# Four transformer layers of two mixer types over 256 tokens

A Trainium2 kernel in Tile, and a series of changes to it. Each change is traced through the code, then its result is given.

The kernel keeps the residual of 256 tokens in two [128, 1024] tiles, `x_res`, and runs two layers of block 1 (windowed attention with sinks, a pooling mixer, a gated FFN) and two of block 2 (latent attention, gated linear attention, retention, a convolution-gated FFN). The weights of `token_product` and `wide_product` arrive by DMA from the sync queue into `wraw`. ScalarE and VectorE split them into `F32R` high and low parts, and `mm3` accumulates three TensorE products of those parts in PSUM. `token_product` runs token half 1 `LAG = 3` chunks behind half 0, so each split chunk in the five `wsp` slots serves both halves and its callbacks evacuate each finished accumulator. Much of the scratch is carved by `arena` from four `big` tiles that later hold the FFN gates, and Tile derives all semaphores from the tile accesses.

## The inputs

The reference program's inputs, by name, type and shape:

~~~text
x: float32 [1, 256, 1024]
c: float32 [1, 1024]
positions: int32 [1, 256]
ada_w: float32 [2, 1024, 6144]
ada_b: float32 [2, 6144]
w_in: float32 [2, 1024, 1280]
b_in: float32 [2, 1280]
sinks: float32 [2, 8]
pool_w: float32 [2, 4, 128, 128]
pool_scale: float32 [2, 512]
w_out: float32 [2, 1024, 1024]
w_gate: float32 [2, 1024, 2816]
w_up: float32 [2, 1024, 2816]
w_down: float32 [2, 2816, 1024]
g_pre_mix: float32 [2, 1024]
g_post_mix: float32 [2, 1024]
g_pre_ffn: float32 [2, 1024]
g_post_ffn: float32 [2, 1024]
attn_norm_2: float32 [2, 1024]
w_in_2: float32 [2, 1024, 2256]
mla_q_norm_2: float32 [2, 384]
mla_w_uq_2: float32 [2, 384, 768]
mla_kv_norm_2: float32 [2, 256]
mla_w_ukv_2: float32 [2, 256, 1024]
mla_out_norm_2: float32 [2, 512]
gla_w_gate_2: float32 [2, 16, 128]
gla_b_gate_2: float32 [2, 128]
gla_out_norm_2: float32 [2, 256]
ret_out_norm_2: float32 [2, 256]
w_out_2: float32 [2, 1024, 1024]
ffn_norm_2: float32 [2, 1024]
ffn_w_up_2: float32 [2, 1024, 5632]
ffn_conv_w_2: float32 [2, 3, 2816]
ffn_conv_b_2: float32 [2, 2816]
ffn_w_down_2: float32 [2, 2816, 1024]
final_norm_2: float32 [1024]
~~~

## The kernel

This version passes the check below.

~~~python
from contextlib import ExitStack
import numpy as np
import concourse.bass as bass
import concourse.tile as tile
from concourse import mybir
from concourse._compat import with_exitstack
F32 = mybir.dt.float32
F32R = mybir.dt.float32r
BF16 = mybir.dt.bfloat16
I32 = mybir.dt.int32
AF = mybir.ActivationFunctionType
ALU = mybir.AluOpType
P = 128
D = 1024
KD = 8
DFF = 2816
NC = DFF // P
EPS = 1e-6
NEG = -1e30
LEVELS = (64, 32, 16, 8, 4, 2, 1)
RAW_BUFS = 5
HI_BUFS = 5
CH = 1024
LAG = 3
def _const_arrays():
    i = np.arange(P)
    out = {}
    out["ident"] = np.eye(P, dtype=np.float32)
    bands = np.zeros((3, 4, P, P), np.float64)
    for g, w in enumerate((2, 4, 8, 16)):
        for t in range(2):
            tok = i + P * t
            cnt = np.minimum(tok + 1, w)
            for which, src in ((t, tok[:, None]),) + (((2, i[:, None]),) if t else ()):
                inside = (src <= tok[None]) & (src > tok[None] - w)
                bands[which, g] = inside / cnt[None] - (src == tok[None])
    out["bands"] = np.ascontiguousarray(bands.transpose(2, 0, 1, 3)).astype(np.float32)
    lower = np.where(i[None, :] <= i[:, None], 0.0, NEG)
    prev = np.where(i[None, :] > i[:, None], 0.0, NEG)
    out["masks"] = np.concatenate([prev, lower], 1).astype(np.float32)
    inv = 500000.0 ** (-np.arange(0, 16, 2) / 16.0)
    out["invf"] = np.tile(inv.astype(np.float32), (P, 2))
    def rope(dim):
        f = (10000.0 ** (-np.arange(0, dim, 2) / dim)).astype(np.float32)
        ang = np.arange(2 * P, dtype=np.float32)[:, None] * f[None]
        c, s = np.cos(ang.astype(np.float64)), np.sin(ang.astype(np.float64))
        return np.concatenate([c, c], 1), np.concatenate([-s, s], 1)
    c64, s64 = rope(64)
    c32, s32 = rope(32)
    out["rope_t"] = np.concatenate(
        [np.concatenate([c64.T, c64.T], 0), np.concatenate([s64.T, s64.T], 0)], 1
    ).astype(np.float32)
    tok = np.concatenate([c64, s64, c32, s32], 1).reshape(2, P, 192)
    out["rope_k"] = np.ascontiguousarray(tok.transpose(1, 0, 2)).astype(np.float32)
    gam = 1.0 - 2.0 ** (-5.0 - np.arange(4))
    diff = i[None, :] - i[:, None]
    dec = np.zeros((P, 2, 4, P))
    for h in range(4):
        dec[:, 0, h] = np.where(diff >= 0, gam[h] ** np.maximum(diff, 0), 0.0)
        dec[:, 1, h] = gam[h] ** (diff + P)
    out["decay"] = (dec * 32.0 ** -0.5).astype(np.float32)
    tm = np.zeros((P, 9, P))
    lm = np.zeros((P, 8, P), np.int32)
    for n, s in enumerate(LEVELS):
        upper = (i & s) != 0
        start = (i // s) * s
        end = start + s
        r = i[:, None]
        tm[:, n] = np.where(
            upper[None], (r >= start[None]) & (r <= i[None]), (r > i[None]) & (r < end[None])
        )
        x = i[:, None] ^ i[None, :]
        lm[:, n] = (x >= s) & (x < 2 * s) & (diff > 0)
    lm[:, 7] = np.eye(P)
    tm[:, 7] = i[:, None] > i[None]
    tm[:, 8] = i[:, None] <= i[None]
    out["tmat"] = (tm / 16.0).astype(np.float32)
    out["lmask"] = lm
    return out
@with_exitstack
def two_blocks_kernel(ctx: ExitStack, tc: tile.TileContext, I: dict, out: bass.AP):
    nc = tc.nc
    act, dve, pool_e, pe, sp = nc.scalar, nc.vector, nc.gpsimd, nc.tensor, nc.sync
    cpool = ctx.enter_context(tc.tile_pool(name="cpool", bufs=1))
    wraw = ctx.enter_context(tc.tile_pool(name="wraw", bufs=RAW_BUFS))
    wsp = ctx.enter_context(tc.tile_pool(name="wsp", bufs=HI_BUFS))
    work = ctx.enter_context(tc.tile_pool(name="work", bufs=2))
    accp = ctx.enter_context(tc.tile_pool(name="accp", bufs=4, space=bass.MemoryType.PSUM))
    psp = ctx.enter_context(tc.tile_pool(name="psp", bufs=4, space=bass.MemoryType.PSUM))
    def acc_tile():
        return accp.tile([P, 512], F32, tag="acc", name="acc")
    def ps_tile():
        return psp.tile([P, 512], F32, tag="ps", name="ps")
    def stt(out, in0, scalar, in1, op0, op1):
        dve.scalar_tensor_tensor(out=out, in0=in0, scalar=scalar, in1=in1, op0=op0, op1=op1)
    def tt(out, in0, in1, op, eng=None):
        (eng or dve).tensor_tensor(out=out, in0=in0, in1=in1, op=op)
    def copy_act(out, in_, scale=1.0):
        act.activation(out=out, in_=in_, func=AF.Copy, scale=scale)
    def hi_lo(hi, lo, src):
        copy_act(hi, src)
        tt(lo, src, hi.bitcast(F32), ALU.subtract)
    def bcast(ap1d, n):
        return ap1d.rearrange("(o n) -> o n", o=1).to_broadcast([P, n])
    ident = cpool.tile([P, P], F32, name="ident")
    sp.dma_start(out=ident, in_=I["ident"])
    x_res = [cpool.tile([P, D], F32, name=f"x{t}") for t in range(2)]
    rows = cpool.tile([20, P], F32, name="rows")
    sp.dma_start(out=rows[0:8], in_=I["c"].rearrange("o (k p) -> (o k) p", p=P))
    sp.dma_start(out=rows[8:16], in_=I["pool_scale"].rearrange("l (k p) -> (l k) p", p=P))
    posi = cpool.tile([2, P], I32, name="posi")
    sp.dma_start(out=posi, in_=I["positions"].rearrange("o (t p) -> (o t) p", p=P))
    for t in range(2):
        sp.dma_start(out=x_res[t], in_=I["x"][0, t * P:(t + 1) * P, :])
    mhalf = cpool.tile([P, 8], F32, name="mhalf")
    pool_e.memset(mhalf, -0.5)
    ones = cpool.tile([P, P], F32, name="ones")
    pool_e.memset(ones, 1.0)
    NH = NC // 2
    def g_tiles():
        return [cpool.tile([P, NH * 256], F32R, tag=f"big{n}", name="g").rearrange("p (c t) -> p c t", t=256)
                for n in range(4)]
    def g_at(g, c):
        n = 2 * (c // NH)
        return g[n][:, c % NH, :], g[n + 1][:, c % NH, :]
    xT_hi = cpool.tile([P, 2, KD, P], F32R, name="xT_hi")
    xT_lo = cpool.tile([P, 2, KD, P], F32R, name="xT_lo")
    def arena():
        parts = [cpool.tile([P, NH * 256], F32, tag=f"big{n}", name="arena") for n in range(4)]
        used = [0] * 4
        def take(*shape):
            n = int(np.prod(shape))
            w = next(i for i in range(4) if used[i] + n <= NH * 256)
            v = parts[w][:, used[w]:used[w] + n]
            used[w] += n
            if len(shape) == 2:
                v = v.rearrange("p (a b) -> p a b", b=shape[1])
            elif len(shape) == 3:
                v = v.rearrange("p (a b c) -> p a b c", b=shape[1], c=shape[2])
            return v
        return take
    def load_raw(src, a, n):
        raw = wraw.tile([P, CH], F32, tag="raw", name="raw")
        r = raw[:, :a * n].rearrange("p (a n) -> p a n", n=n)
        sp.dma_start(out=r, in_=src)
        return raw, r
    def load_split(src, a, n):
        raw, _ = load_raw(src, a, n)
        hi = wsp.tile([P, CH], F32R, tag="whi", name="whi")
        lo = wsp.tile([P, CH], F32R, tag="wlo", name="wlo")
        hi_lo(hi[:, :a * n], lo[:, :a * n], raw[:, :a * n])
        v = lambda t: t[:, :a * n].rearrange("p (a n) -> p a n", n=n)
        return v(hi), v(lo)
    def mm3(ps, xh, xl, wh, wl, first, last):
        pe.matmul(ps, lhsT=xh, rhs=wh, start=first, stop=False)
        pe.matmul(ps, lhsT=xh, rhs=wl, start=False, stop=False)
        pe.matmul(ps, lhsT=xl, rhs=wh, start=False, stop=last)
    def token_product(chunks, operand, done):
        ps = {}
        held = {}
        n = len(chunks)
        for step in range(n + LAG):
            for t, j in ((0, step), (1, step - LAG)):
                if not 0 <= j < n:
                    continue
                src, a, width, items = chunks[j]
                if t == 0:
                    held[j] = load_split(src, a, width)
                wh, wl = held[j]
                for idx, c0, c1, kt, key, first, last in items:
                    if first:
                        ps[t, key] = acc_tile()
                    xh, xl = operand(t, kt)
                    mm3(ps[t, key][:, :c1 - c0], xh, xl, wh[:, idx, c0:c1], wl[:, idx, c0:c1], first, last)
                    if last:
                        done(t, key, ps[t, key])
                if t == 1:
                    held.pop(j)
    def row_chunks(w, order):
        order = list(order)
        out_chunks = []
        for j, k in enumerate(order):
            items = [(0, half * 512, half * 512 + 512, k, half, j == 0, j == len(order) - 1) for half in range(2)]
            out_chunks.append((w[k * P:(k + 1) * P, :].rearrange("(k p) n -> p k n", p=P), 1, D, items))
        return out_chunks
    def col_chunks(w, blocks):
        out_chunks = []
        for key, c0, c1 in blocks:
            n = c1 - c0
            per = 4 if n <= 256 else 2
            for k0 in range(0, KD, per):
                src = w[k0 * P:(k0 + per) * P, c0:c1].rearrange("(k p) n -> p k n", p=P)
                items = [(k, 0, n, k0 + k, key, k0 + k == 0, k0 + k == KD - 1) for k in range(per)]
                out_chunks.append((src, per, n, items))
        return out_chunks
    x_operand = lambda t, kt: (xT_hi[:, t, kt, :], xT_lo[:, t, kt, :])
    def g_operand(g):
        return lambda t, kt: tuple(a[:, t * P:(t + 1) * P] for a in g_at(g, kt))
    def square_sum(src, n, acc):
        sq = work.tile([P, 512], BF16, tag="sq", name="sq", bufs=1)
        act.activation(out=sq[:, :n], in_=src, func=AF.Square, accum_out=acc)
    def rstd_of(parts, n, tag="rs"):
        ss = work.tile([P, 2], F32, tag=tag + "s", name="ss")
        for h, src in enumerate(parts):
            square_sum(src, src.shape[-1], ss[:, h:h + 1])
        ve = work.tile([P, 1], F32, tag=tag + "v", name="ve")
        if len(parts) == 2:
            tt(ve, ss[:, 0:1], ss[:, 1:2], ALU.add)
            dve.tensor_scalar(out=ve, in0=ve, scalar1=1.0 / n, scalar2=EPS, op0=ALU.mult, op1=ALU.add)
        else:
            dve.tensor_scalar(out=ve, in0=ss[:, 0:1], scalar1=1.0 / n, scalar2=EPS, op0=ALU.mult, op1=ALU.add)
        r = work.tile([P, 1], F32, tag=tag + "r", name="rs")
        tt(r, ve, mhalf[:, 0:1], ALU.pow, pool_e)
        return r
    def head_rstd(sq, heads, d):
        ss = work.tile([P, 8], F32, tag="hss", name="hss")
        dve.tensor_reduce(out=ss[:, :heads], in_=sq, axis=mybir.AxisListType.X, op=ALU.add)
        dve.tensor_scalar(out=ss[:, :heads], in0=ss[:, :heads], scalar1=1.0 / d, scalar2=EPS,
                          op0=ALU.mult, op1=ALU.add)
        r = work.tile([P, 8], F32, tag="hrs", name="hrs")
        tt(r[:, :heads], ss[:, :heads], mhalf[:, :heads], ALU.pow, pool_e)
        return r[:, :heads]
    def to_xT(t, k0, src):
        ps = ps_tile()
        n = src.shape[-1] // P
        for k in range(n):
            pe.transpose(ps[:, k * P:(k + 1) * P], src[:, k * P:(k + 1) * P], ident)
        v = ps[:, :n * P].rearrange("p (k q) -> p k q", q=P)
        hi_lo(xT_hi[:, t, k0:k0 + n, :], xT_lo[:, t, k0:k0 + n, :], v)
    def norm_in(t, gain, shift=None):
        x = x_res[t]
        r = rstd_of([x[:, :512], x[:, 512:]], D)
        for h in range(2):
            s = slice(h * 512, h * 512 + 512)
            y = work.tile([P, 512], F32, tag="hn", name="hn")
            stt(y, x[:, s], r, gain[:, s], ALU.mult, ALU.mult)
            if shift is not None:
                tt(y, y, shift[:, s], ALU.add)
            to_xT(t, 4 * h, y)
    ps = ps_tile()
    pe.transpose(ps[:, :16], rows[:16, :], ident[:16, :16])
    colT = cpool.tile([P, 16], F32, name="colT")
    act.activation(out=colT[:, :8], in_=ps[:, :8], func=AF.Silu)
    dve.tensor_copy(colT[:, 8:16], ps[:, 8:16])
    masks = cpool.tile([P, 256], BF16, name="masks")
    identb = cpool.tile([P, P], BF16, name="identb")
    dve.tensor_copy(identb, ident)
    b1 = ExitStack()
    b1p = b1.enter_context(tc.tile_pool(name="b1p", bufs=1))
    mask_f = b1p.tile([P, 256], F32, name="mask_f")
    sp.dma_start(out=mask_f, in_=I["masks"])
    dve.tensor_copy(masks, mask_f)
    bands = b1p.tile([P, 3, 4, P], F32, name="bands")
    cs = b1p.tile([P, 2, 16], F32, name="cs")
    sn = b1p.tile([P, 2, 16], F32, name="sn")
    def block1_tables():
        sp.dma_start(out=bands, in_=I["bands"])
        invf = b1p.tile([P, 2, 8], F32, name="invf")
        sp.dma_start(out=invf, in_=I["invf"].rearrange("p (t f) -> p t f", t=2))
        posf = b1p.tile([2, P], F32, name="posf")
        dve.tensor_copy(posf, posi)
        ps = ps_tile()
        pe.transpose(ps[:, :2], posf, ident[:2, :2])
        pos = b1p.tile([P, 2], F32, name="pos")
        dve.tensor_copy(pos, ps[:, :2])
        W = b1p.tile([P, 6, 16], F32, name="ropew")
        ang, n, nh, nl, c, m = (W[:, j] for j in range(6))
        for t in range(2):
            dve.tensor_scalar(out=ang[:, 8 * t:8 * t + 8], in0=invf[:, t], scalar1=pos[:, t:t + 1],
                              scalar2=None, op0=ALU.mult)
        magic = 1.5 * 2.0 ** 23
        dve.tensor_scalar(out=n, in0=ang, scalar1=float(1 / (2 * np.pi)), scalar2=magic, op0=ALU.mult, op1=ALU.add)
        dve.tensor_scalar(out=n, in0=n, scalar1=magic, scalar2=None, op0=ALU.subtract)
        coarse = magic * 2.0 ** 11
        dve.tensor_scalar(out=nh, in0=n, scalar1=coarse, scalar2=None, op0=ALU.add)
        dve.tensor_scalar(out=nh, in0=nh, scalar1=coarse, scalar2=None, op0=ALU.subtract)
        tt(nl, n, nh, ALU.subtract)
        rest = 2 * np.pi
        for bits in (9, 21, 33, 45):
            part = np.floor(rest * 2.0 ** bits) / 2.0 ** bits
            rest -= part
            for piece in (nh, nl):
                stt(ang, piece, float(-part), ang, ALU.mult, ALU.add)
        pi = float(np.float32(3.1415925))
        dve.tensor_scalar(out=ang, in0=ang, scalar1=pi, scalar2=-pi, op0=ALU.min, op1=ALU.max)
        dve.tensor_scalar(out=c, in0=ang, scalar1=float(np.pi / 2), scalar2=None, op0=ALU.add)
        dve.tensor_scalar(out=m, in0=c, scalar1=pi, scalar2=float(-2 * np.pi), op0=ALU.is_gt, op1=ALU.mult)
        tt(c, c, m, ALU.add)
        dve.tensor_scalar(out=c, in0=c, scalar1=pi, scalar2=-pi, op0=ALU.min, op1=ALU.max)
        v = lambda a: a.rearrange("p (t f) -> p t f", t=2)
        act.activation(out=sn[:, :, 8:16], in_=v(ang), func=AF.Sin)
        act.activation(out=cs[:, :, 0:8], in_=v(c), func=AF.Sin)
        dve.tensor_scalar(out=sn[:, :, 0:8], in0=sn[:, :, 8:16], scalar1=-1.0, scalar2=None, op0=ALU.mult)
        dve.tensor_copy(cs[:, :, 8:16], cs[:, :, 0:8])
    def modulation(l, s):
        acc = b1p.tile([P, D], F32, tag="macc", name="macc", bufs=2)
        pool_e.memset(acc, 0.0)
        sp.dma_start(out=acc[0:1, :], in_=I["ada_b"][l:l + 1, s * D:(s + 1) * D])
        for k in range(KD):
            src = I["ada_w"][l, k * P:(k + 1) * P, s * D:(s + 1) * D]
            _, r = load_raw(src.rearrange("(k p) n -> p k n", p=P), 1, D)
            stt(acc, r[:, 0, :], colT[:, k:k + 1], acc, ALU.mult, ALU.add)
        res = []
        for h in range(2):
            ps = ps_tile()
            pe.matmul(ps, lhsT=ones, rhs=acc[:, h * 512:h * 512 + 512], start=True, stop=True)
            res.append(ps)
        return res
    def mod_shift(l, s, tag):
        o = b1p.tile([P, D], F32, tag=tag, name=tag)
        for h, ps in enumerate(modulation(l, s)):
            copy_act(o[:, h * 512:h * 512 + 512], ps)
        return o
    def mod_gain(l, s, g, tag, plus):
        gb = b1p.tile([P, D], F32, tag="gb", name="gb")
        sp.dma_start(out=gb, in_=bcast(g, D))
        o = b1p.tile([P, D], F32, tag=tag, name=tag)
        for h, ps in enumerate(modulation(l, s)):
            c = slice(h * 512, h * 512 + 512)
            stt(o[:, c], ps, plus, gb[:, c], ALU.add, ALU.mult)
        return o
    def residual(t, ps, half, rstd=None, gain=None):
        s = slice(half * 512, half * 512 + 512)
        x = x_res[t][:, s]
        if rstd is None:
            tt(x, ps, x, ALU.add)
            return
        m = work.tile([P, 512], F32, tag="hn", name="rm")
        stt(m, ps, rstd, gain[:, s], ALU.mult, ALU.mult)
        tt(x, x, m, ALU.add)
    def rotate(dst, scr, heads, t):
        shape = [P, heads, 16]
        a = scr[:, 0:heads, :]
        b = scr[:, heads:2 * heads, :]
        tt(a, dst[:, :, 0:16], cs[:, t:t + 1, :].to_broadcast(shape), ALU.mult)
        half = [P, heads, 8]
        tt(b[:, :, 0:8], dst[:, :, 8:16], sn[:, t:t + 1, 0:8].to_broadcast(half), ALU.mult)
        tt(b[:, :, 8:16], dst[:, :, 0:8], sn[:, t:t + 1, 8:16].to_broadcast(half), ALU.mult)
        tt(dst[:, :, 0:16], a, b, ALU.add)
    def block1_layer(l):
        a_m = mod_gain(l, 1, I["g_pre_mix"][l], "ada_a", 1.0)
        s_m = mod_shift(l, 0, "ada_s")
        if l == 0:
            block1_tables()
        b_in = b1p.tile([P, 1280], F32, tag="b_in", name="b_in")
        sp.dma_start(out=b_in, in_=bcast(I["b_in"][l], 1280))
        sink = b1p.tile([P, 8], F32, tag="sink", name="sink")
        sp.dma_start(out=sink, in_=bcast(I["sinks"][l], 8))
        pw = b1p.tile([P, 4, P], F32, tag="pw", name="pw")
        sp.dma_start(out=pw, in_=I["pool_w"][l].rearrange("g c d -> c g d"))
        for t in range(2):
            norm_in(t, a_m, s_m)
        take = arena()
        prob1, probT1, prob0, probT0 = take(8, 256), take(2, 8, P), take(8, P), take(1, 8, P)
        prob, probT = [prob0, prob1], [probT0, probT1]
        qz, kz, vz, uz, qT, kT = ([take(*s), take(*s)] for s in
                                  ((8, 64), (2, 64), (128,), (512,), (4, P), (P,)))
        scr = [take(16, 16), take(16, 16)]
        pooled = [take(4, P)] * 2
        st = [[take(8) for _ in range(6)] for _ in range(2)]
        deferred = {}
        def on_kv(t, ps):
            tt(kz[t].rearrange("p h d -> p (h d)"), ps[:, 0:128], b_in[:, 512:640], ALU.add)
            tt(vz[t], ps[:, 128:256], b_in[:, 640:768], ALU.add)
            rotate(kz[t], scr[t], 2, t)
            p2 = ps_tile()
            pe.transpose(p2[:, :P], kz[t].rearrange("p h d -> p (h d)"), ident)
            copy_act(kT[t], p2[:, :P])
        def on_u(t, ps):
            tt(uz[t], ps, b_in[:, 768:1280], ALU.add)
            p2 = ps_tile()
            for g in range(4):
                c = slice(g * P, g * P + P)
                pe.matmul(p2[:, c], lhsT=uz[t][:, c], rhs=bands[:, t, g, :], start=True, stop=t == 0)
                if t:
                    pe.matmul(p2[:, c], lhsT=uz[0][96:128, c], rhs=bands[96:128, 2, g, :], start=False, stop=True)
            copy_act(pooled[t].rearrange("p g q -> p (g q)"), p2)
            p3 = ps_tile()
            for g in range(4):
                pe.matmul(p3[:, g * P:g * P + P], lhsT=pw[:, g, :], rhs=pooled[t][:, g, :], start=True, stop=True)
            for g in range(4):
                c = slice(g * P, g * P + P)
                scale = colT[:, 8 + 4 * l + g:9 + 4 * l + g]
                hi = xT_hi[:, t, 4 + g, :]
                copy_act(hi, p3[:, c], scale)
                stt(xT_lo[:, t, 4 + g, :], p3[:, c], scale, hi.bitcast(F32), ALU.mult, ALU.subtract)
        def on_q(t, ps):
            pairs = lambda a: a.rearrange("p (e j d) -> p j e d", e=2, d=64)
            tt(qz[t].rearrange("p (j e) d -> p j e d", e=2), pairs(ps), pairs(b_in[:, 0:512]), ALU.add)
            rotate(qz[t], scr[t], 8, t)
            p2 = ps_tile()
            flat = qz[t].rearrange("p h d -> p (h d)")
            for j in range(4):
                pe.transpose(p2[:, j * P:j * P + P], flat[:, j * P:j * P + P], ident)
            copy_act(qT[t].rearrange("p j q -> p (j q)"), p2, 0.125)
            mx, nm, sm, es, den, rd = st[t]
            nk = 1 + t
            w = nk * P
            per = 4 // nk
            mk = masks[:, 128 * (1 - t):].rearrange("p (o k) -> p o k", o=1).to_broadcast([P, per, w])
            for b in range(nk):
                sb = [ps_tile() for e in range(2)]
                for e in range(2):
                    pe.matmul(sb[e], lhsT=identb, rhs=mk, start=True, stop=False)
                for n in range(per):
                    for kb in range(nk):
                        for e in range(2):
                            c = n * w + kb * P
                            pe.matmul(sb[e][:, c:c + P], lhsT=qT[t][64 * e:64 * e + 64, b * per + n, :],
                                      rhs=kT[kb if t else 0][64 * e:64 * e + 64, :],
                                      start=False, stop=n == per - 1 and kb == nk - 1)
                for e in range(2):
                    sv = sb[e].rearrange("p (h k) -> p h k", k=w)
                    h0 = 4 * e + b * per
                    hs = slice(h0, h0 + per)
                    dve.tensor_reduce(out=mx[:, hs], in_=sv, axis=mybir.AxisListType.X, op=ALU.max)
                    tt(mx[:, hs], mx[:, hs], sink[:, hs], ALU.max)
                    dve.tensor_scalar(out=nm[:, hs], in0=mx[:, hs], scalar1=-1.0, scalar2=None, op0=ALU.mult)
                    for n in range(per):
                        h = h0 + n
                        act.activation(out=prob[t][:, h, :], in_=sv[:, n, :], func=AF.Exp, bias=nm[:, h:h + 1],
                                       accum_out=sm[:, h:h + 1])
            tt(es, sink, nm, ALU.add)
            act.activation(out=es, in_=es, func=AF.Exp)
            tt(den, sm, es, ALU.add)
            dve.reciprocal(rd, den)
            for hb in range(0, 8, 4 // nk):
                p2 = ps_tile()
                for n in range(4 // nk):
                    h = hb + n
                    d = work.tile([P, P], F32, tag="dg", name="dg")
                    dve.tensor_scalar(out=d, in0=ident, scalar1=rd[:, h:h + 1], scalar2=None, op0=ALU.mult)
                    for kb in range(nk):
                        c = (kb * (4 // nk) + n) * P
                        pe.matmul(p2[:, c:c + P], lhsT=prob[t][:, h, kb * P:kb * P + P], rhs=d, start=True, stop=True)
                o = probT[t][:, :, hb:hb + 4 // nk, :]
                i = p2.rearrange("p (k h q) -> p k h q", k=nk, q=P)
                if (hb // (4 // nk)) % 2:
                    dve.tensor_copy(o, i)
                else:
                    copy_act(o, i)
            def values():
                p4 = ps_tile()
                for h in range(8):
                    e = h // 4
                    for kb in range(nk):
                        pe.matmul(p4[64 * (h % 2):64 * (h % 2) + 64, (h // 2) * P:(h // 2) * P + P],
                                  lhsT=vz[kb if t else 0][:, 64 * e:64 * e + 64], rhs=probT[t][:, kb, h, :],
                                  start=kb == 0, stop=kb == nk - 1)
                hi_lo(xT_hi[:, t, 0:4, :], xT_lo[:, t, 0:4, :], p4.rearrange("p (k q) -> p k q", q=P))
            deferred[t] = values
        def on_proj(t, key, ps):
            if key == "u":
                deferred[t]()
            {"kv": on_kv, "q": on_q, "u": on_u}[key](t, ps)
        token_product(col_chunks(I["w_in"][l], (("kv", 512, 768), ("q", 0, 512), ("u", 768, 1280))),
                      x_operand, on_proj)
        g_m = mod_gain(l, 2, I["g_post_mix"][l], "ada_g", 0.0)
        a_f = mod_gain(l, 4, I["g_pre_ffn"][l], "ada_a", 1.0)
        s_f = mod_shift(l, 3, "ada_s")
        def finish(gain, nxt):
            got = {}
            def done(t, key, ps):
                got[t, key] = ps
                if (t, 1 - key) not in got:
                    return
                r = rstd_of([got[t, 0], got[t, 1]], D)
                for h in range(2):
                    residual(t, got[t, h], h, r, gain)
                if nxt:
                    nxt(t)
            return done
        token_product(row_chunks(I["w_out"][l], (4, 5, 6, 7, 0, 1, 2, 3)), x_operand,
                      finish(g_m, lambda t: norm_in(t, a_f, s_f)))
        g_f = mod_gain(l, 5, I["g_post_ffn"][l], "ada_g", 0.0)
        gt = g_tiles()
        def gate(c, ps):
            s = work.tile([P, 256], F32, tag="sg", name="sg")
            act.activation(out=s, in_=ps[:, 0:256], func=AF.Silu)
            g = work.tile([P, 256], F32, tag="gr", name="gr")
            tt(g, ps[:, 256:512], s, ALU.mult)
            hi_lo(*g_at(gt, c), g)
        wide_product(I["w_gate"][l], I["w_up"][l], gate)
        token_product(row_chunks(I["w_down"][l], range(NC)), g_operand(gt), finish(g_f, None))
    def wide_product(wa, wb, gate):
        for c in range(NC):
            cols = slice(c * P, c * P + P)
            ws = [load_split(w[:, cols].rearrange("(k p) n -> p k n", p=P), KD, P) for w in (wa, wb)]
            ps = acc_tile()
            for half, (wh, wl) in enumerate(ws):
                o = ps[:, half * 256:half * 256 + 256]
                for k in range(KD):
                    pe.matmul(o, lhsT=wh[:, k, :], rhs=xT_hi[:, :, k, :], start=k == 0, stop=False)
                    pe.matmul(o, lhsT=wh[:, k, :], rhs=xT_lo[:, :, k, :], start=False, stop=False)
                    pe.matmul(o, lhsT=wl[:, k, :], rhs=xT_hi[:, :, k, :], start=False, stop=k == KD - 1)
            gate(c, ps)
    for l in range(2):
        block1_layer(l)
    b1.close()
    b2p = ctx.enter_context(tc.tile_pool(name="b2p", bufs=1))
    rope_t = b2p.tile([P, 2, 256], F32, name="rope_t")
    sp.dma_start(out=rope_t, in_=I["rope_t"].rearrange("p (c t) -> p c t", c=2))
    rope_k = b2p.tile([P, 2, 192], F32, name="rope_k")
    sp.dma_start(out=rope_k, in_=I["rope_k"])
    decay = b2p.tile([P, 2, 4, P], F32, name="decay")
    sp.dma_start(out=decay, in_=I["decay"])
    tmat = b2p.tile([P, 9, P], F32, name="tmat")
    sp.dma_start(out=tmat, in_=I["tmat"])
    lmask = b2p.tile([P, 8, P], I32, name="lmask")
    sp.dma_start(out=lmask, in_=I["lmask"])
    def gain_tile(src, n, tag):
        g = b2p.tile([P, n], F32, tag=tag, name=tag)
        sp.dma_start(out=g, in_=bcast(src, n))
        return g
    def block2_layer(l):
        an = gain_tile(I["attn_norm_2"][l], D, "gain")
        qn = gain_tile(I["mla_q_norm_2"][l], 384, "qn")
        kvn = gain_tile(I["mla_kv_norm_2"][l], 256, "kvn")
        mon = gain_tile(I["mla_out_norm_2"][l], 512, "mon")
        grn = b2p.tile([P, 512], F32, tag="grn", name="grn")
        sp.dma_start(out=grn[:, 0:256], in_=bcast(I["gla_out_norm_2"][l], 256))
        sp.dma_start(out=grn[:, 256:512], in_=bcast(I["ret_out_norm_2"][l], 256))
        gw = b2p.tile([17, P], F32, tag="gw", name="gw")
        sp.dma_start(out=gw[0:16, :], in_=I["gla_w_gate_2"][l])
        sp.dma_start(out=gw[16:17, :], in_=I["gla_b_gate_2"][l:l + 1, :])
        crow = b2p.tile([88, P], F32, tag="crow", name="crow")
        sp.dma_start(out=crow[0:66, :], in_=I["ffn_conv_w_2"][l].rearrange("w (c p) -> (w c) p", p=P))
        sp.dma_start(out=crow[66:88, :], in_=I["ffn_conv_b_2"][l].rearrange("(c p) -> c p", p=P))
        ps = ps_tile()
        pe.transpose(ps[:, :88], crow, ident[:88, :88])
        ccol = b2p.tile([P, 88], F32, tag="ccol", name="ccol")
        copy_act(ccol, ps[:, :88])
        take = arena()
        uqn = take(3, 4, P)
        uqr = take(2, 3, 256)
        ukv = take(2, 1024)
        wq = I["mla_w_uq_2"][l].rearrange("(k p) (h c) -> p k h c", p=P, h=4)
        for k in range(3):
            sp.dma_start(out=uqn[:, k], in_=wq[:, k, :, 0:128])
            sp.dma_start(out=uqr[:, 0, k].rearrange("p (h c) -> p h c", h=4), in_=wq[:, k, :, 128:192])
        sp.dma_start(out=ukv, in_=I["mla_w_ukv_2"][l].rearrange("(k p) n -> p k n", p=P))
        halves = lambda n: uqr[:, n].rearrange("p k (h c) -> p (k h) c", h=4)
        pool_e.tensor_copy(halves(1)[:, :, 0:32], halves(0)[:, :, 32:64])
        pool_e.tensor_copy(halves(1)[:, :, 32:64], halves(0)[:, :, 0:32])
        for t in range(2):
            norm_in(t, an)
        cqT = take(3, P)
        ckT = take(2, P)
        cz = take(384)
        krT = [take(P), take(P)]
        knT = [take(4, P), take(4, P)]
        vv = [take(512), take(512)]
        qnT_ = [take(4, P), take(4, P)]
        qrT_ = [take(2, P), take(2, P)]
        rt = take(2, P)
        kr = take(4, 64)
        tmp = lambda tag, *shape: b2p.tile([P, *shape], F32, tag=tag, name=tag)
        mp = tmp("mp", 4, 256)
        mpT = tmp("mpT", 2, 4, P)
        q_l = mp.rearrange("p a b -> p (a b)").rearrange("p (a b) -> p a b", b=P)
        k_l = mpT.rearrange("p k h q -> p (k h) q")
        ya = [tmp(f"ya{t}", 512) for t in range(2)]
        yb = tmp("yb", 512)
        gz = tmp("gz", 256)
        vg = [tmp(f"vg{t}", 256) for t in range(2)]
        vr = [tmp(f"vr{t}", 256) for t in range(2)]
        sgl = tmp("sgl", 2, 256)
        lrT = tmp("lrT", P)
        gT_ = [tmp(f"gT{t}", 2, P) for t in range(2)]
        k128 = tmp("k128", P)
        rT = [tmp(f"rT{t}", 2, P) for t in range(2)]
        sA = tmp("sA", 512)
        sX = tmp("sX", 512)
        sq = tmp("sq2", 512)
        la = tmp("la", 3, P)
        rr = tmp("rr", 2, 8, 32)
        sg2 = tmp("sg2", 512)
        fE = q_l
        gps = {}
        deferred = {}
        def norm_cols(ps, n, gain, dst):
            r = rstd_of([ps], n, "rb")
            stt(dst, ps, r, gain, ALU.mult, ALU.mult)
        def on_cq(t, ps):
            qnT, qrT = qnT_[t], qrT_[t]
            norm_cols(ps[:, :384], 384, qn, cz)
            p2 = ps_tile()
            for k in range(3):
                pe.transpose(p2[:, k * P:k * P + P], cz[:, k * P:k * P + P], ident)
            copy_act(cqT.rearrange("p k q -> p (k q)"), p2[:, :384])
            p3 = ps_tile()
            for h in range(4):
                for k in range(3):
                    pe.matmul(p3[:, h * P:h * P + P], lhsT=uqn[:, k, h, :], rhs=cqT[:, k, :],
                              start=k == 0, stop=k == 2)
            copy_act(qnT.rearrange("p k q -> p (k q)"), p3)
            p4 = ps_tile()
            for n in range(4):
                for k in range(3):
                    pair = slice(P * (n % 2), P * (n % 2) + P)
                    w = uqr[:, n // 2, k, pair]
                    pe.matmul(p4[:, n * P:n * P + P], lhsT=w, rhs=cqT[:, k, :], start=k == 0, stop=k == 2)
            pv = p4.rearrange("p (s h q) -> p s h q", s=2, q=P)
            tok = slice(t * P, t * P + P)
            ct = rope_t[:, 0:1, tok].to_broadcast([P, 2, P])
            sn_ = rope_t[:, 1:2, tok].to_broadcast([P, 2, P])
            tt(qrT, pv[:, 0], ct, ALU.mult)
            tt(rt, pv[:, 1], sn_, ALU.mult)
            tt(qrT, qrT, rt, ALU.add)
        def on_ckv(t, ps):
            ckz = cz[:, :256]
            norm_cols(ps[:, :256], 256, kvn, ckz)
            z = ps[:, 256:320]
            c64, s64 = rope_k[:, t, 0:64], rope_k[:, t, 64:128]
            tt(kr[:, 0, :], z, c64, ALU.mult)
            tt(kr[:, 1, 0:32], z[:, 32:64], s64[:, 0:32], ALU.mult)
            tt(kr[:, 1, 32:64], z[:, 0:32], s64[:, 32:64], ALU.mult)
            tt(kr[:, 2:4, :], kr[:, 0:1, :].to_broadcast([P, 2, 64]), kr[:, 1:2, :].to_broadcast([P, 2, 64]), ALU.add)
            p2 = ps_tile()
            for k in range(2):
                pe.transpose(p2[:, k * P:k * P + P], ckz[:, k * P:k * P + P], ident)
            pe.transpose(p2[:, 256:384], kr[:, 2:4, :].rearrange("p a d -> p (a d)"), ident)
            copy_act(ckT.rearrange("p k q -> p (k q)"), p2[:, :256])
            dve.tensor_copy(krT[t], p2[:, 256:384])
            p3 = ps_tile()
            ukh = ukv.rearrange("p k (h c) -> p k h c", h=4)
            for h in range(4):
                for k in range(2):
                    pe.matmul(p3[:, h * P:h * P + P], lhsT=ukh[:, k, h, 0:128], rhs=ckT[:, k, :],
                              start=k == 0, stop=k == 1)
            copy_act(knT[t].rearrange("p k q -> p (k q)"), p3)
            p4 = ps_tile()
            for k in range(2):
                pe.matmul(p4, lhsT=ckT[:, k, :], rhs=ukh[:, k, :, 128:256], start=k == 0, stop=k == 1)
            dve.tensor_copy(vv[t], p4)
            mla(t)
        def mla(t):
            qnT, qrT = qnT_[t], qrT_[t]
            nk = 1 + t
            w = nk * P
            sc = 192.0 ** -0.5
            mx = work.tile([P, 4], F32, tag="mmx", name="mmx")
            sm = work.tile([P, 4], F32, tag="msm", name="msm")
            rd = work.tile([P, 4], F32, tag="mrd", name="mrd")
            sb = [ps_tile() for b in range(2)]
            for n in range(2):
                for kb in range(nk):
                    for b in range(2):
                        o = sb[b][:, n * w + kb * P:n * w + kb * P + P]
                        pe.matmul(o, lhsT=qnT[:, 2 * n + b, :], rhs=knT[kb][:, 2 * n + b, :], start=True, stop=False)
                        if kb == nk - 1:
                            pe.matmul(o, lhsT=identb, rhs=masks[:, 128:256], start=False, stop=False)
                        e = slice(64 * b, 64 * b + 64)
                        pe.matmul(o, lhsT=qrT[e, n, :], rhs=krT[kb][e, :], start=False, stop=True)
            for b in range(2):
                sv = sb[b][:, :2 * w].rearrange("p (h k) -> p h k", k=w)
                hs = slice(2 * b, 2 * b + 2)
                dve.tensor_reduce(out=mx[:, hs], in_=sv, axis=mybir.AxisListType.X, op=ALU.max)
                dve.tensor_scalar(out=mx[:, hs], in0=mx[:, hs], scalar1=-sc, scalar2=None, op0=ALU.mult)
                for n in range(2):
                    m = 2 * b + n
                    act.activation(out=mp[:, m, :w], in_=sv[:, n, :], func=AF.Exp, bias=mx[:, m:m + 1], scale=sc,
                                   accum_out=sm[:, m:m + 1])
            dve.reciprocal(rd, sm)
            for kb in range(nk):
                p2 = ps_tile()
                for h in range(4):
                    pe.transpose(p2[:, h * P:h * P + P], mp[:, h, kb * P:kb * P + P], ident)
                copy_act(mpT[:, kb].rearrange("p h q -> p (h q)"), p2)
            p3 = ps_tile()
            for h in range(4):
                m = 2 * (h % 2) + h // 2
                for kb in range(nk):
                    pe.matmul(p3[:, h * P:h * P + P], lhsT=mpT[:, kb, m, :], rhs=vv[kb][:, h * P:h * P + P],
                              start=kb == 0, stop=kb == nk - 1)
            o = ya[t]
            hv = lambda a: a.rearrange("p (h d) -> p h d", h=4)
            up = lambda a: a.rearrange("p (h o) -> p h o", o=1).to_broadcast([P, 4, P])
            by_bank = lambda a: a.rearrange("p (n b d) -> p b n d", n=2, b=2)
            for b in range(2):
                rdb = rd[:, 2 * b:2 * b + 2].rearrange("p (n o) -> p n o", o=1).to_broadcast([P, 2, P])
                tt(by_bank(o)[:, b], by_bank(p3)[:, b], rdb, ALU.mult)
            act.activation(out=sq, in_=o, func=AF.Square)
            r = head_rstd(hv(sq), 4, 128)
            tt(hv(o), hv(o), up(r), ALU.mult)
            tt(o, o, mon, ALU.mult)
            deferred[t] = lambda: to_xT(t, 0, o)
        def on_gqkv(t, ps):
            gT = gT_[t]
            copy_act(gz[:, :256], ps[:, :256])
            dve.tensor_copy(vg[t], ps[:, 256:512])
            p2 = ps_tile()
            for n in range(2):
                pe.transpose(p2[:, n * P:n * P + P], gz[:, n * P:n * P + P], ident)
            copy_act(gT[:, 0, :], p2[:, 0:P], 32.0 ** -0.5)
            copy_act(gT[:, 1, :], p2[:, P:2 * P])
        def on_gg(t, ps):
            gT = gT_[t]
            act.activation(out=sgl[:, t], in_=ps[:, 16:272], func=AF.Silu)
            lrz = work.tile([P, 16], F32, tag="lrz", name="lrz")
            dve.tensor_copy(lrz, ps[:, 0:16])
            p2 = ps_tile()
            pe.transpose(p2[0:16, 0:P], lrz, ident)
            pool_e.memset(lrT[0:17, :], 1.0)
            dve.tensor_copy(lrT[0:16, :], p2[0:16, 0:P])
            p3 = ps_tile()
            pe.matmul(p3[:, 0:P], lhsT=lrT[0:17, :], rhs=gw, start=True, stop=True)
            gk = p3[:, 0:P]
            act.activation(out=la[:, 0], in_=gk, func=AF.Abs)
            act.activation(out=la[:, 1], in_=la[:, 0], func=AF.Exp, scale=-1.0)
            act.activation(out=la[:, 1], in_=la[:, 1], func=AF.Ln, bias=1.0)
            stt(la[:, 2], gk, 0.0, la[:, 1], ALU.min, ALU.subtract)
            for half in range(2):
                p4 = ps_tile()
                if half == 0:
                    pe.matmul(p4, lhsT=la[:, 2], rhs=tmat[:, 0:4, :], start=True, stop=True)
                else:
                    pe.matmul(p4[:, 0:384], lhsT=la[:, 2], rhs=tmat[:, 4:7, :], start=True, stop=True)
                    pe.matmul(p4[:, 384:512], lhsT=la[:, 2], rhs=tmat[:, 7 + t, :], start=True, stop=True)
                act.activation(out=fE[:, 4 * half:4 * half + 4, :].rearrange("p a b -> p (a b)"), in_=p4, func=AF.Exp)
            ks = k_l[:, 0:7, :]
            nq = 8 if t else 7
            tt(ks, fE[:, :7, :], gT[:, 1:2, :].to_broadcast([P, 7, P]), ALU.mult)
            if t == 0:
                tt(k128, fE[:, 7, :], gT[:, 1, :], ALU.mult)
            tt(q_l[:, :nq, :], fE[:, :nq, :], gT[:, 0:1, :].to_broadcast([P, nq, P]), ALU.mult)
            pool_e.memset(sA, 0.0)
            for group in range(2):
                p5 = [ps_tile() for h in range(4)]
                for lev in range(4 * group, 4 * group + 4):
                    for h in range(4):
                        rows_ = slice(32 * h, 32 * h + 32)
                        kk = ks[rows_, lev, :] if lev < 7 else gT[rows_, 1, :]
                        qq = q_l[rows_, lev, :] if lev < 7 else gT[rows_, 0, :]
                        c = (lev % 4) * P
                        pe.matmul(p5[h][:, c:c + P], lhsT=kk, rhs=qq, start=True, stop=True)
                for h in range(4):
                    for lev in range(4 * group, 4 * group + 4):
                        c = (lev % 4) * P
                        dve.copy_predicated(sA[:, h * P:h * P + P], lmask[:, lev, :], p5[h][:, c:c + P])
            if t:
                p6 = [ps_tile() for h in range(4)]
                for h in range(4):
                    rows_ = slice(32 * h, 32 * h + 32)
                    pe.matmul(p6[h][:, 0:P], lhsT=k128[rows_, :], rhs=q_l[rows_, 7, :], start=True, stop=True)
                for h in range(4):
                    copy_act(sX[:, h * P:h * P + P], p6[h][:, 0:P])
            gps[t] = ps_tile()
            values(gps[t][:, 0:256], t, vg)
        def values(o, t, v):
            for h in range(4):
                c = slice(64 * h, 64 * h + 64)
                q = slice(h * P, h * P + P)
                if t:
                    pe.matmul(o[:, c], lhsT=sX[:, q], rhs=v[0][:, c], start=True, stop=False)
                pe.matmul(o[:, c], lhsT=sA[:, q], rhs=v[t][:, c], start=t == 0, stop=True)
        def on_rqkv(t, ps):
            zv = ps[:, 0:256].rearrange("p (h d) -> p h d", h=8)
            c32 = rope_k[:, t:t + 1, 128:160]
            s32 = rope_k[:, t:t + 1, 160:192]
            tt(rr[:, 0], zv, c32.to_broadcast([P, 8, 32]), ALU.mult)
            tt(rr[:, 1, :, 0:16], zv[:, :, 16:32], s32[:, :, 0:16].to_broadcast([P, 8, 16]), ALU.mult)
            tt(rr[:, 1, :, 16:32], zv[:, :, 0:16], s32[:, :, 16:32].to_broadcast([P, 8, 16]), ALU.mult)
            tt(rr[:, 0], rr[:, 0], rr[:, 1], ALU.add)
            copy_act(vr[t], ps[:, 256:512])
            p2 = ps_tile()
            flat = rr[:, 0].rearrange("p h d -> p (h d)")
            for n in range(2):
                pe.transpose(p2[:, n * P:n * P + P], flat[:, n * P:n * P + P], ident)
            copy_act(rT[t].rearrange("p a q -> p (a q)"), p2[:, :256])
            p3 = [ps_tile() for h in range(4)]
            for kb in range(1 + t):
                for h in range(4):
                    rows_ = slice(32 * h, 32 * h + 32)
                    pe.matmul(p3[h][:, kb * P:kb * P + P], lhsT=rT[t - kb][rows_, 1, :], rhs=rT[t][rows_, 0, :],
                              start=True, stop=True)
            for h in range(4):
                for kb in range(1 + t):
                    tt((sA, sX)[kb][:, h * P:h * P + P], p3[h][:, kb * P:kb * P + P], decay[:, kb, h], ALU.mult)
            values(gps[t][:, 256:512], t, vr)
        def on_rg(t, ps):
            act.activation(out=sg2[:, 256:512], in_=ps[:, 0:256], func=AF.Silu)
            tt(sg2[:, 256:512], sg2[:, 256:512], grn[:, 256:512], ALU.mult)
            tt(sg2[:, 0:256], sgl[:, t], grn[:, 0:256], ALU.mult)
            o = yb
            hv = lambda a: a.rearrange("p (h d) -> p h d", h=8)
            act.activation(out=sq, in_=gps[t], func=AF.Square)
            r = head_rstd(hv(sq), 8, 64)
            tt(hv(o), hv(gps[t]), r.rearrange("p (h o) -> p h o", o=1).to_broadcast([P, 8, 64]), ALU.mult)
            tt(o, o, sg2, ALU.mult)
            to_xT(t, 4, o)
        table = {"cq": on_cq, "ckv": on_ckv, "gqkv": on_gqkv, "gg": on_gg, "rqkv": on_rqkv, "rg": on_rg}
        def on_proj(t, key, ps):
            if key == "rg":
                deferred[t]()
            table[key](t, ps)
        blocks = (("cq", 0, 384), ("ckv", 384, 704), ("gqkv", 704, 1216), ("gg", 1216, 1488),
                  ("rqkv", 1488, 2000), ("rg", 2000, 2256))
        token_product(col_chunks(I["w_in_2"][l], blocks), x_operand, on_proj)
        fn = gain_tile(I["ffn_norm_2"][l], D, "gain")
        def finish(nm, nxt):
            def done(t, key, ps):
                residual(t, ps, key)
                if key == 1 and nxt:
                    nxt(t)
            return done
        token_product(row_chunks(I["w_out_2"][l], range(KD)), x_operand, finish('mix', lambda t: norm_in(t, fn)))
        gt = g_tiles()
        def gate(c, ps):
            r = work.tile([P, 256], F32, tag="sg", name="cr")
            w = lambda n: ccol[:, n * NC + c:n * NC + c + 1]
            act.activation(out=r, in_=ps[:, 0:256], func=AF.Identity, scale=w(2), bias=w(3))
            stt(r[:, 1:], ps[:, 0:255], w(1), r[:, 1:], ALU.mult, ALU.add)
            stt(r[:, 2:], ps[:, 0:254], w(0), r[:, 2:], ALU.mult, ALU.add)
            act.activation(out=r, in_=r, func=AF.Silu)
            g = work.tile([P, 256], F32, tag="gr", name="gr")
            tt(g, ps[:, 256:512], r, ALU.mult)
            hi_lo(*g_at(gt, c), g)
        up = I["ffn_w_up_2"][l]
        wide_product(up[:, :DFF], up[:, DFF:], gate)
        fin = None
        if l == 1:
            fin = gain_tile(I["final_norm_2"], D, "gain")
        def last(t):
            r = rstd_of([x_res[t][:, :512], x_res[t][:, 512:]], D)
            for h in range(2):
                s = slice(h * 512, h * 512 + 512)
                o = work.tile([P, 512], F32, tag="hn", name="on")
                stt(o, x_res[t][:, s], r, fin[:, s], ALU.mult, ALU.mult)
                sp.dma_start(out=out[0, t * P:(t + 1) * P, s], in_=o)
        token_product(row_chunks(I["ffn_w_down_2"][l], range(NC)), g_operand(gt),
                      finish('ff', last if l == 1 else None))
    for l in range(2):
        block2_layer(l)
_INS = ['x', 'c', 'positions', 'ada_w', 'ada_b', 'w_in', 'b_in', 'sinks', 'pool_w', 'pool_scale', 'w_out', 'w_gate',
        'w_up', 'w_down', 'g_pre_mix', 'g_post_mix', 'g_pre_ffn', 'g_post_ffn', 'attn_norm_2', 'w_in_2',
        'mla_q_norm_2', 'mla_w_uq_2', 'mla_kv_norm_2', 'mla_w_ukv_2', 'mla_out_norm_2', 'gla_w_gate_2',
        'gla_b_gate_2', 'gla_out_norm_2', 'ret_out_norm_2', 'w_out_2', 'ffn_norm_2', 'ffn_w_up_2', 'ffn_conv_w_2',
        'ffn_conv_b_2', 'ffn_w_down_2', 'final_norm_2']
def kernel(**inputs):
    import concourse.bacc as _bacc
    from concourse.bass_utils import run_bass_kernel_spmd as _run
    nc = _bacc.Bacc("TRN2", target_bir_lowering=False, num_devices=1)
    arrays, args = {}, {}
    values = {name: np.ascontiguousarray(inputs[name]) for name in _INS}
    values.update(_const_arrays())
    for name, a in values.items():
        arrays[f"in_{name}_dram"] = a
        args[name] = nc.dram_tensor(f"in_{name}_dram", a.shape, mybir.dt.from_np(a.dtype), kind="ExternalInput").ap()
    out = nc.dram_tensor("out_0_dram", (1, 256, 1024), F32, kind="ExternalOutput").ap()
    with tile.TileContext(nc) as tc:
        two_blocks_kernel(tc, args, out)
    r = _run(nc, [arrays], core_ids=[0])
    return r.results[0]["out_0_dram"]
~~~

## The check

Each version is built for the chip and then run in the instruction-level simulator with its race detector on. The run must end, and the outputs must be finite and agree with the reference within bounds. A version can fail by a data race (a PSUM bank conflict among them), a semaphore race, a deadlock, NaN or inf, wrong values, a read of memory that it has not written, or a refusal by the build. The simulator fills memory that was never written with NaN and refuses most reads of bytes that still belong to an earlier tile. Tile gives a tile its slot at its first write; tiles of one tag take their slots in the order in which the code first writes them, while other ready work may be reordered; a deadlock over slots is found when the kernel is built.

## Change 1, to the kernel above

This one passes the check and is taken as given; some later changes start from it.

~~~diff
--- before.py
+++ after.py
@@ -10,6 +10,7 @@
 I32 = mybir.dt.int32
 AF = mybir.ActivationFunctionType
 ALU = mybir.AluOpType
+DBG = None
 P = 128
 D = 1024
 KD = 8
@@ -102,6 +103,11 @@
         tt(lo, src, hi.bitcast(F32), ALU.subtract)
     def bcast(ap1d, n):
         return ap1d.rearrange("(o n) -> o n", o=1).to_broadcast([P, n])
+    def dbg(name, ap):
+        if DBG is not None:
+            d = nc.dram_tensor("dbg_" + name, ap.shape, F32, kind="ExternalOutput").ap()
+            DBG["dbg_" + name] = 1
+            sp.dma_start(out=d, in_=ap)
     ident = cpool.tile([P, P], F32, name="ident")
     sp.dma_start(out=ident, in_=I["ident"])
     x_res = [cpool.tile([P, D], F32, name=f"x{t}") for t in range(2)]
@@ -350,6 +356,7 @@
         sp.dma_start(out=pw, in_=I["pool_w"][l].rearrange("g c d -> c g d"))
         for t in range(2):
             norm_in(t, a_m, s_m)
+            dbg(f"hT1_{l}_{t}", xT_hi[:, t].bitcast(F32))
         take = arena()
         prob1, probT1, prob0, probT0 = take(8, 256), take(2, 8, P), take(8, P), take(1, 8, P)
         prob, probT = [prob0, prob1], [probT0, probT1]
@@ -455,6 +462,9 @@
             {"kv": on_kv, "q": on_q, "u": on_u}[key](t, ps)
         token_product(col_chunks(I["w_in"][l], (("kv", 512, 768), ("q", 0, 512), ("u", 768, 1280))),
                       x_operand, on_proj)
+        for t in range(2):
+            dbg(f"mT1_{l}_{t}", xT_hi[:, t].bitcast(F32))
+            dbg(f"qz1_{l}_{t}", qz[t])
         g_m = mod_gain(l, 2, I["g_post_mix"][l], "ada_g", 0.0)
         a_f = mod_gain(l, 4, I["g_pre_ffn"][l], "ada_a", 1.0)
         s_f = mod_shift(l, 3, "ada_s")
@@ -467,6 +477,7 @@
                 r = rstd_of([got[t, 0], got[t, 1]], D)
                 for h in range(2):
                     residual(t, got[t, h], h, r, gain)
+                dbg(f"b1_{l}_{'ff' if nxt is None else 'mix'}_{t}", x_res[t])
                 if nxt:
                     nxt(t)
             return done
@@ -797,10 +808,14 @@
         blocks = (("cq", 0, 384), ("ckv", 384, 704), ("gqkv", 704, 1216), ("gg", 1216, 1488),
                   ("rqkv", 1488, 2000), ("rg", 2000, 2256))
         token_product(col_chunks(I["w_in_2"][l], blocks), x_operand, on_proj)
+        for t in range(2):
+            dbg(f"mT2_{l}_{t}", xT_hi[:, t].bitcast(F32))
         fn = gain_tile(I["ffn_norm_2"][l], D, "gain")
         def finish(nm, nxt):
             def done(t, key, ps):
                 residual(t, ps, key)
+                if key == 1:
+                    dbg(f"b2_{l}_{nm}_{t}", x_res[t])
                 if key == 1 and nxt:
                     nxt(t)
             return done
~~~

## Change 2, on top of change 1

~~~diff
--- before.py
+++ after.py
@@ -687,10 +687,7 @@
             o = ya[t]
             hv = lambda a: a.rearrange("p (h d) -> p h d", h=4)
             up = lambda a: a.rearrange("p (h o) -> p h o", o=1).to_broadcast([P, 4, P])
-            by_bank = lambda a: a.rearrange("p (n b d) -> p b n d", n=2, b=2)
-            for b in range(2):
-                rdb = rd[:, 2 * b:2 * b + 2].rearrange("p (n o) -> p n o", o=1).to_broadcast([P, 2, P])
-                tt(by_bank(o)[:, b], by_bank(p3)[:, b], rdb, ALU.mult)
+            tt(hv(o), hv(p3), up(rd), ALU.mult)
             act.activation(out=sq, in_=o, func=AF.Square)
             r = head_rstd(hv(sq), 4, 128)
             tt(hv(o), hv(o), up(r), ALU.mult)
~~~

The change replaces the two `by_bank` multiplies of `p3` by `rd` in `mla` with one multiply over all four heads. Two things are to be checked: whether column `h` of `rd` holds the reciprocal sum of the head that `hv(p3)` holds at index `h`, and whether `up(rd)` broadcasts to the shape of `hv(o)` and `hv(p3)`.

In `mla`, slot n of `sb[b]` holds head 2n + b, and its sum goes to `sm[:, m:m + 1]` with `m = 2 * b + n`, so the columns of `rd` are heads 0, 2, 1, 3. The value product reads `mpT[:, kb, m, :]` with `m = 2 * (h % 2) + h // 2`, so `hv(p3)` holds heads 0, 1, 2, 3. Heads 1 and 2 therefore get each other's reciprocal sum.

`up(rd)` is [128, 4, 128], the shape of `hv(o)` and `hv(p3)`.

The lines after the multiply decide. A row's sum contains exp(0) = 1 and at most 256 terms no larger, so the exchange scales a whole head row by one positive, finite factor f. `head_rstd(hv(sq), 4, 128)` sees a mean square f² times as large, and `tt(hv(o), hv(o), up(r), ALU.mult)` divides by its root, so f cancels. Only `EPS`, 1e-6, does not scale with f, and with gains and weights of ordinary size it is small beside the mean square of values built from a latent that `norm_cols` normalises. The rows that meet `mon` keep their values up to `EPS` and rounding.

Verdict: it passes the check.

Result: the version passed the check.

## Change 3, on top of change 1

~~~diff
--- before.py
+++ after.py
@@ -680,9 +680,8 @@
                 copy_act(mpT[:, kb].rearrange("p h q -> p (h q)"), p2)
             p3 = ps_tile()
             for h in range(4):
-                m = 2 * (h % 2) + h // 2
                 for kb in range(nk):
-                    pe.matmul(p3[:, h * P:h * P + P], lhsT=mpT[:, kb, m, :], rhs=vv[kb][:, h * P:h * P + P],
+                    pe.matmul(p3[:, h * P:h * P + P], lhsT=mpT[:, kb, h, :], rhs=vv[kb][:, h * P:h * P + P],
                               start=kb == 0, stop=kb == nk - 1)
             o = ya[t]
             hv = lambda a: a.rearrange("p (h d) -> p h d", h=4)
~~~

The change removes the index `m` from the value product in `mla`, so that `mpT` is read at `h` itself. Two things are to be checked: whether `mpT[:, kb, h, :]` holds the probabilities of the head whose values are `vv[kb][:, h * P:h * P + P]`, and whether the `by_bank` multiply scales each head of `p3` by the `rd` column of the same probabilities.

Slot n of `sb[b]` holds head 2n + b, and the exponentials go to `mp[:, m, :w]` with `m = 2 * b + n`. The transposes copy `mp[:, h, ...]` to the same index of `mpT`, so `mpT` holds heads 0, 2, 1, 3. `vv[kb]` comes from `ukh[:, k, :, 128:256]` in the order 0, 1, 2, 3. With `mpT[:, kb, h, :]`, block 1 of `p3` weights head 1's values by head 2's probabilities, and block 2 weights head 2's values by head 1's.

`by_bank(p3)[:, 1]` is blocks 1 and 3, scaled by `rd` columns 2 and 3. Column 2 is the sum of head 1, whose probabilities are no longer in block 1, so the scale is mismatched too. That second fault comes after the product and is one factor per row and head, which `head_rstd` divides out apart from `EPS`.

The exchanged weights over the keys remain, since one factor per row cannot change their ratios. Token 0, which sees a single key, is spared; every later row carries wrong heads through `to_xT` and the `w_out_2` product into `x_res`.

Verdict: it gives wrong values.

Result: the version gave wrong values.

~~~text
output 0 (1, 256, 1024): relative error 9.529e-01 (under 2e-2 is asked for); farthest at (0, 201, 621): 4.823179721832275 for -7.634039402008057
~~~

## Change 4, to the kernel above

~~~diff
--- before.py
+++ after.py
@@ -508,12 +508,12 @@
     sp.dma_start(out=tmat, in_=I["tmat"])
     lmask = b2p.tile([P, 8, P], I32, name="lmask")
     sp.dma_start(out=lmask, in_=I["lmask"])
-    def gain_tile(src, n, tag):
-        g = b2p.tile([P, n], F32, tag=tag, name=tag)
+    def gain_tile(src, n, tag, pool=None):
+        g = (pool or b2p).tile([P, n], F32, tag=tag, name=tag)
         sp.dma_start(out=g, in_=bcast(src, n))
         return g
     def block2_layer(l):
-        an = gain_tile(I["attn_norm_2"][l], D, "gain")
+        an = gain_tile(I["attn_norm_2"][l], D, "gain", cpool)
         qn = gain_tile(I["mla_q_norm_2"][l], 384, "qn")
         kvn = gain_tile(I["mla_kv_norm_2"][l], 256, "kvn")
         mon = gain_tile(I["mla_out_norm_2"][l], 512, "mon")
~~~

The change gives `gain_tile` an optional pool and allocates `an` from `cpool` instead of `b2p`, leaving `fn` and `fin` in `b2p`. Two things are to be checked: whether SBUF holds the additional 4 KiB per partition of `cpool` beside the other pools open with it, and whether the second layer's load of `an` into its single slot follows every `norm_in` read of the first layer's.

The SBUF page of the Trainium skill gives 224 KiB per partition, about 208 KiB (212,992 bytes) after the DMA scratch. When `b2p` opens, `b1p` is closed. `cpool` held 72,544 bytes: the four `big` tiles take 45,056, `xT_hi` and `xT_lo` 16,384, `x_res` 8,192, the rest 2,912. `an` makes it 76,640. `wraw` takes 20,480 (5 × 4,096), `wsp` 40,960, `work` 11,072 with each slot rounded up to 32 bytes, so 149,152 bytes are taken and no more than 63,840 remain.

`b2p` does not shrink, because `fn` and `fin` still use its `"gain"` slot of 4,096 bytes. Its constants take 16,384 bytes, the gains and the `gw`, `crow` and `ccol` tiles 12,128, and the tiles from `tmp` 38,400: 66,912 bytes. That exceeds what remains by at least 3,072, so the pool cannot be placed.

The second place holds. `an` has one slot in `cpool`, and Tile makes layer 1's load wait for the release of layer 0's tile, which depends on both `norm_in(t, an)` calls. The kernel fails on space alone, before anything executes.

Verdict: the build refuses it.

Result: the version was refused by the build.

~~~text
ValueError: Not enough space for pool "b2p" with 65.34375 kb per partition, max_allocated=0 in MemoryType.SB. There was 62.1875 kb per partition left
  Pool allocated at kernel.py:500
  line 852, in kernel: two_blocks_kernel(tc, args, out)
~~~
